# Two transformer layers: gated linear and softmax-free attention, plus squared-ReLU MLP

A Trainium2 kernel in Tile, and a series of changes to it. Each change is traced through the code, then its result is given.

The kernel carries 256 tokens of width 2048 through two layers, keeping the residual in four `xb` tiles and turning 128-by-128 blocks on PE into transposed operands. In the large weight products each fp32 factor is split into a high and a low part, three matmuls per product accumulate into PSUM banks tagged `m1` to `m8`, and some pairs of contraction tiles (`FAST`) use seven block products in place of eight. An opening part written as straight code loads the first gains and `xb[0]`, and it multiplies the first weight columns. The rest is recorded as `Plan.Piece` objects with engine, length and dependencies, then emitted by `plan.run` inside `tc.manual_schedule`, with holds that number the shared `act`, `t2`, `bank` and `norm` slots. Tracked reads and writes of tiles supply the waits between engines and DMAs.

## The inputs

The reference program's inputs, by name, type and shape:

~~~text
x: float32 [1, 256, 2048]
attn_norm: float32 [2, 2048]
w_in: float32 [2, 2048, 6160]
w_gate_up: float32 [2, 16, 512]
b_gate: float32 [2, 512]
gla_out_norm: float32 [2, 128]
sb_q_norm: float32 [2, 128]
sb_k_norm: float32 [2, 128]
sb_out_norm: float32 [2, 128]
w_o: float32 [2, 2048, 2048]
mlp_norm: float32 [2, 2048]
w_up: float32 [2, 2048, 8192]
w_down: float32 [2, 8192, 2048]
~~~

## The kernel

This version passes the check below. Parts that the changes do not touch are left out, as marked.

~~~python
import heapq
import math
from contextlib import ExitStack, nullcontext
import concourse.bass as bass
import concourse.tile as tile
from concourse import mybir
from concourse._compat import with_exitstack
from concourse.masks import make_identity
F32 = mybir.dt.float32
F32R = mybir.dt.float32r
BF16 = mybir.dt.bfloat16
AF = mybir.ActivationFunctionType
ALU = mybir.AluOpType
AX = mybir.AxisListType
P = 128
EPS = 1e-6
WARM0, WARM1 = 10, 5
T2 = 5
NORMS = 4
STEPS = [0, 0, 1, 1, 1, 2, 3, 1, 3, 2, 3, 3, 4, 4, 5, 5, 6, 5, 5, 6, 6, 6, 7, 7]
FAST = (1, 3, 5, 6)
ADDED = (2, 7)
ROWS = ("iv", "ik", "qk")
BIG = ("up", "down") + ROWS
ACTS = 17
DEPTH = 2
D = 2048
T = 256
NT = T // P
KT = D // P
DFF = 4 * D
H = 8
DK = 64
DV = 128
CHUNK = 64
RANK = 16
GATE_TAU = 16.0
NEG = -1e30
C_GQ, C_GK, C_GV, C_GG = 0, 512, 1024, 2048
C_LR = 3072
C_SQ, C_SK, C_SV = 3088, 4112, 5136
class Plan:
    GAP = 0.06
    SAME = {"DVE": 0.115, "ACT": 0.06}
    CALM = 0.5
    class Hold:
        def __init__(self, kind):
            self.kind = kind
            self.m = None
            self.left = 0
    class Piece:
        def __init__(self, engine, length, fn, deps, lag):
            self.engine, self.length, self.fn, self.lag = engine, length, fn, lag
            self.deps = deps
            self.users = []
            self.after = []
            self.apart = False
            self.takes = []
            self.frees = []
            self.gives = []
    def __init__(self):
        self.pieces = []
# ... lines 63 to 68 left out
    def add(self, engine, length, fn, *deps, lag=0.0):
        self.pieces.append(Plan.Piece(engine, length, fn, Plan.flat(deps), lag))
        return self.pieces[-1]
# ... lines 72 to 79 left out
    def release(self, hold, *pieces):
        for p in Plan.flat(pieces):
            p.frees.append(hold)
            hold.left += 1
    def run(self, stock):
        for p in self.pieces:
            p.deps = Plan.flat([p.deps, p.after])
# ... lines 87 to 89 left out
        for p in self.pieces:
            if p.engine == "PE":
                t += p.length
                p.due = t - p.length
        wait = {p: len(p.deps) for p in self.pieces}
        topo = [p for p in self.pieces if not p.deps]
        for p in topo:
# ... lines 97 to 202 left out
):
    nc = tc.nc
    PSUM = bass.MemoryType.PSUM
    uid = [0]
    def nm(s):
        uid[0] += 1
        return f"{s}_{uid[0]}"
    cpool = ctx.enter_context(tc.tile_pool(name="const", bufs=1, side="right"))
    xpool = ctx.enter_context(tc.tile_pool(name="resid", bufs=1, side="right"))
    apool = ctx.enter_context(tc.tile_pool(name="acts", bufs=ACTS))
    ppool = ctx.enter_context(tc.tile_pool(name="parts", bufs=4))
    wpool = ctx.enter_context(tc.tile_pool(name="weights", bufs=3, side="right"))
    tpool = ctx.enter_context(tc.tile_pool(name="temps", bufs=2, side="right"))
    spool = ctx.enter_context(tc.tile_pool(name="stats", bufs=6, side="right"))
    pools = {}
    scopes = {}
    def open_scope(space, **want):
# ... lines 220 to 222 left out
        for key, bufs in want.items():
            pools[key] = es.enter_context(
                tc.tile_pool(
                    name=nm(key), bufs=bufs, reuse_waits="tile",
                    **({"space": PSUM} if space == "psum" else {}),
                )
            )
    ctx.callback(lambda: [scopes.pop(k).close() for k in ("psum", "sbuf")])
    def act_tile(dt, shape=(P, 4, T)):
        return apool.tile(list(shape), dt, tag="act", name=nm("act"))
    def new_bank(m):
        return pools["m"].tile([P, 512], F32, tag=f"m{m}", name=nm(f"m{m}_"))
# ... lines 235 to 238 left out
    ATT = ("wg", "ident16", "mask16", "tri", "nones", "gmask", "reset", "v4", "lr", "lrT", "ha", "hh", "hl", "hA", "on", "dec", "S", "kdz", "kd", "eg")
    MLP = ("whi5", "dlo", "sxh", "sx", "ts", "raw2")
    MANUAL = {mybir.EngineType.PE, mybir.EngineType.DVE, mybir.EngineType.Activation}
    def tmp(tag, shape, dt=F32, bufs=2):
        pool = pools["att"] if tag in ATT else pools["mlp"] if tag in MLP else tpool
        return pool.tile(list(shape), dt, tag=tag, name=nm(tag), bufs=bufs)
    open_scope("psum", m=1)
    turn_of = [0]
    def t2_tile(hold=None, shape=(P, 512)):
        if hold is None:
            m = turn_of[0] = (turn_of[0] + 1) % T2
        else:
            m = hold.m
        return tpool.tile(list(shape), F32, tag=f"t2_{m}", name=nm("t"), bufs=1)
    def stat(n):
        return spool.tile([P, n], F32, tag=f"st{n}", name=nm("st"))
    def f32(ap):
        return ap.bitcast(F32)
    ident = cpool.tile([P, P], F32, name="ident")
    make_identity(nc, ident)
    kdz = {}
    kc = {}
    def new_kdz():
        kdz["t"] = tmp("kdz", [P, 3, 512], bufs=1)
        nc.gpsimd.memset(kdz["t"], 0.0)
    def build_constants(holds):
        for key, shape, dt in (
            ("ident16", (P, P), BF16), ("mask16", (P, P), BF16), ("tri", (P, P), F32R),
            ("nones", (P, P), F32R), ("gmask", (P, CHUNK), F32), ("reset", (P, T), F32),
        ):
            kc[key] = tmp(key, shape, dt, bufs=1)
# ... lines 270 to 295 left out
        nc.gpsimd.memset(reset, 1.0)
        nc.gpsimd.memset(
            reset.rearrange("p (n c) -> p n c", c=CHUNK)[:, :, 0:1], 0.0
        )
        new_kdz()
        kc["lrT"] = tmp("lrT", [RANK + 1, T], bufs=1)
        nc.gpsimd.memset(kc["lrT"], 1.0)
    NA = KT * DEPTH
    NB = NA + 4 * DEPTH
    graw = {}
    gcol = [cpool.tile([P, NA], F32, name="gcol_a"), cpool.tile([P, NB], F32, name="gcol_b")]
    cols = {}
    def load_gains(b, srcs, hold=None, queue=None):
        r = 0
        graw[b] = t2_tile(hold)[: (NA, NB)[b], :P]
        for key, src, n in srcs:
            (queue or nc.sync).dma_start(
                graw[b][r : r + DEPTH * n, :], src.rearrange("l (k p) -> (l k) p", p=P)
            )
            cols[key] = (b, r, n)
            r += DEPTH * n
    def turn_gains(b):
        n = (NA, NB)[b]
        pg = ps_tile()
        nc.tensor.transpose(pg[:, :n], graw[b], ident[:n, :n])
        return nc.vector.tensor_copy(gcol[b], pg[:, :n]).ins
    def gain(key, l, k=0):
        b, r0, n = cols[key]
        c = r0 + l * n + k
        return gcol[b][:, c : c + 1]
    def load_gate_up(l):
        kc["wg"] = tmp("wg", [RANK + 1, 512], bufs=1)
        nc.sync.dma_start(kc["wg"][0:RANK], w_gate_up[l])
        nc.sync.dma_start(kc["wg"][RANK : RANK + 1], b_gate[l : l + 1, :])
    gqk = cpool.tile([P, DEPTH], F32, name="gqk")
    def load_small(hold):
        load_gains(1, (
            ("sq", sb_q_norm, 1), ("sk", sb_k_norm, 1), ("mlp", mlp_norm, KT),
            ("gla", gla_out_norm, 1), ("so", sb_out_norm, 1),
        ), hold)
    def finish_small():
        turn_gains(1)
        rq, rk = cols["sq"][1], cols["sk"][1]
        nc.vector.scalar_tensor_tensor(
            gqk, gcol[1][:, rq : rq + DEPTH], 1.0 / math.sqrt(DV),
            gcol[1][:, rk : rk + DEPTH], ALU.mult, ALU.mult,
        )
    xb = [xpool.tile([P, NT, 512], F32, name=f"xb{n}") for n in range(4)]
    xv = x.rearrange("b (t p) d -> p (b t) d", p=P)
    ov = out.rearrange("b (t p) d -> p (b t) d", p=P)
    def load_x(n, parts=1):
        w = 512 // parts
        for i in range(parts):
            c = n * 512 + i * w
            nc.sync.dma_start(xb[n][:, :, i * w : (i + 1) * w], xv[:, :, c : c + w])
    clock = [0]
    held = []
    newest = {}
    def after(n, fn):
        held.append((clock[0] + n, fn))
    def tick():
        clock[0] += 1
        due = [h for h in held if h[0] <= clock[0]]
        for h in due:
            held.remove(h)
        with ExitStack() as es:
            for ins in newest.values():
                es.enter_context(tc.issue_after(ins))
            for h in due:
                h[1]()
    def inv_rms_parts(ss, n, width, own=None):
        y, t = own or (stat(n), stat(n))
        def mean():
            nc.vector.tensor_scalar(ss, ss, 1.0 / width, EPS, ALU.mult, ALU.add)
        def root():
            nc.scalar.activation(y, ss, AF.Ln)
            nc.scalar.activation(y, y, AF.Exp, scale=-0.5)
        def step():
            nc.vector.tensor_tensor(t, y, y, ALU.mult)
            nc.vector.scalar_tensor_tensor(t, t, -0.5, ss, ALU.mult, ALU.mult)
            nc.vector.scalar_tensor_tensor(y, t, 1.5, y, ALU.add, ALU.mult)
        return y, (mean, root, step)
    class Operand:
        def __init__(self, key):
            self.key = key
            self.t = {}
            self.x = {}
            self.holds = {}
        def pair(self, i):
            self.t[i] = act_tile(F32R, (P, 2, 2, T))
            return self.t[i]
        def parts(self, k):
            t = self.t[k // 2]
            return t[:, k % 2, 0, :], t[:, k % 2, 1, :]
        def both(self, k):
            return self.t[k // 2][:, k % 2].rearrange("p a t -> p (a t)")
    def fast(i):
        return i in FAST
    def forms(op, i, t, tag, hold):
        keep = tag is None
        e = []
        todo = []
        def sums():
            a11, a21, a12, a22 = (t[:, k, r * P : (r + 1) * P] for k in range(2) for r in range(2))
            n = 4 if keep else 3
            e.append(t2_tile(hold)[:, : n * P].rearrange("p (k c) -> p k c", c=P))
            s = e[0][:, 3, :] if keep else a21
            nc.vector.tensor_tensor(e[0][:, 2, :], a21, a11, ALU.subtract)
            nc.vector.tensor_tensor(s, a21, a22, ALU.subtract)
            nc.vector.tensor_tensor(e[0][:, 0, :], a11, s, ALU.subtract)
            nc.vector.tensor_tensor(e[0][:, 1, :], a12, e[0][:, 0, :], ALU.subtract)
        def high():
            if e:
                if keep:
                    op.x[i] = act_tile(F32R, (P, 4, 2, P))
                else:
                    op.x[i] = tmp(tag, [P, 3, 2, P], F32R, bufs=len(FAST))
                todo.append((op.x[i], e[0]))
            if i not in op.t:
                todo.append((op.pair(i), t))
            for d, src in todo:
                nc.scalar.activation(d[:, :, 0, :], src, AF.Copy)
        def low():
            for d, src in todo:
                nc.vector.tensor_tensor(d[:, :, 1, :], src, f32(d[:, :, 0, :]), ALU.subtract)
        return sums, high, low
# ... lines 422 to 424 left out
        def turn():
            pt = place()
            for j in range(2):
                for tt in range(NT):
                    c = (2 * h2 + j) * P
                    nc.tensor.transpose(
                        pt[:, j * T + tt * P : j * T + (tt + 1) * P],
                        xb[n][:, tt, c : c + P], ident,
                    )
            got.extend((pt[:, j * T : (j + 1) * T], gain(key, l, 2 * i + j)) for j in range(2))
# ... lines 435 to 452 left out
    turned0 = {}
    def norm_operand(op, n, key, l, between=None):
        both = [operand_parts(op, n, h2, key, l, ps_tile) for h2 in range(2)]
        got = None
        if between:
            for part in both:
                part[0]()
            got = between()
        for h2, (turn, high, low, scaled) in enumerate(both):
            i = 2 * n + h2
            if not between:
                turn()
            high()
            low()
            if fast(i):
                k = FAST.index(i)
                if k % 2 == 0:
                    turned0["t"] = act_tile(F32, (P, 2, 2, T))
                turned0[i] = turned0["t"][:, k % 2]
                after(1, lambda scaled=scaled, i=i: scaled(turned0[i]))
        return got
# ... lines 474 to 479 left out
    def new_ssq():
        return spool.tile([P, NT, 4], F32, tag="ssq", name=nm("ssq"), bufs=2)
    def wait_on_x(n):
        pw = ps_tile()
        for _ in range(n):
            nc.tensor.transpose(pw[:, :P], ident, ident)
    def weight_parts(w2d, r0, c0, kt, width, fine=False, halves=1, order=lambda k: None):
        full = 2048 // kt
        raw = wpool.tile([P, kt, full], F32, tag="raw", name=nm("raw"))
# ... lines 489 to 492 left out
        for s in range(2):
            hk = kt // 2
            hi = ppool.tile([P, hk, full], F32R, tag="whi", name=nm("whi"), bufs=4)
            lo = ppool.tile([P, hk, full], F32R, tag="wlo", name=nm("wlo"), bufs=4)
# ... lines 497 to 511 left out
            yield hi, lo
    def first_unit(op, w2d, c0, width, hooks, order):
        acc = [new_bank(m) for m in (5, 7)]
        ahead = None
        for i in range(4):
            def prep(i):
                return list(weight_parts(
                    w2d, 4 * i * P, c0, 4, width, fine=i < 1, halves=2,
                    order=lambda k: order(i, k),
                ))
            parts = ahead or prep(i)
            for s, (whi, wlo) in enumerate(parts):
                for j in range(2):
                    k = 4 * i + 2 * s + j
                    xh, xl = op.parts(k)
                    for tt in range(NT):
                        sl = slice(tt * P, (tt + 1) * P)
                        o = acc[tt][:, :width]
                        nc.tensor.matmul(o, xh[:, sl], whi[:, j, :width], start=k == 0, stop=False)
                        nc.tensor.matmul(o, xh[:, sl], wlo[:, j, :width], start=False, stop=False)
                        st["mm"] = nc.tensor.matmul(
                            o, xl[:, sl], whi[:, j, :width], start=False, stop=k == KT - 1
                        ).ins
                tick()
                if (i, s) in hooks:
                    hooks[(i, s)]()
                if s == 0 and i + 1 < 4:
                    ahead = prep(i + 1)
        return acc
    st = {}
    his = []
    hT = Operand("hT")
    ssq_first = new_ssq()
    load_gains(0, (("attn", attn_norm, KT),), queue=nc.scalar)
    nc.scalar.preload_act_table_set("natural_log_exp_and_others")
    load_x(0, parts=2)
    wait_on_x(WARM0)
    st["first"] = turn_gains(0)
    norm_operand(hT, 0, "attn", 0)
    wait_on_x(WARM1)
    hooks = {}
    def next_x(n):
        load_x(n)
        with tc.issue_after(st["mm"]):
            norm_operand(hT, n, "attn", 0)
    for n, when in ((1, (0, 0)), (2, (0, 1)), (3, (1, 1))):
        hooks[when] = lambda n=n: next_x(n)
    for n in range(4):
        after((3, 5, 6, 7)[n], lambda n=n: norm_squares(n, ssq_first))
    u0 = first_unit(
        hT, w_in[0], C_GV, 512, hooks,
        lambda i, k: his[4 * i + (3 if i else max(1, k))],
    )
# ... lines 565 to 568 left out
    LAND, ADD = 7.0, 6.0
    RING, LOWS, ADDS, RAWS = 5, 4, 2, 5
    DEEP = {"w": 3, "r": RAWS - 3, "p": 4, "q": RING - 4, "l": LOWS, "d": ADDS}
    plan = Plan()
    add, aside, take, release = plan.add, plan.aside, plan.take, plan.release
    free = {m: [] for m in range(1, 9)}
    banks = {}
# ... lines 576 to 580 left out
    def kept():
        return Plan.Hold("act")
    def slot(kind):
        got = slots[kind]
        before = got[-DEEP[kind]] if len(got) >= DEEP[kind] else []
        got.append([])
        return before, got[-1]
    def lazy(make):
        box = []
        def get():
            if not box:
                box.append(make())
            return box[0]
        return get
    def full_tile():
        return lazy(lambda: act_tile(F32, (P, NT, 512)))
    def combine(dst, a, b, op=ALU.add):
        nc.vector.tensor_tensor(dst, a, b, op)
    def vector(dst, a, b, *deps, op=ALU.add):
        return add("DVE", V1, lambda: combine(dst(), a(), b(), op), *deps)
    def squares(n, ss):
        p = add("ACT", 2 * A1, lambda: norm_squares(n, ss(), hold), x_done[n])
        hold = take("t2", p)
        release(hold, p)
        return p
    def norm_end(ss, *deps):
        box = {}
        def total():
            tot = stat(NT)
            box["rr"], box["parts"] = inv_rms_parts(tot, NT, D)
            nc.vector.tensor_reduce(tot, ss(), AX.X, ALU.add)
            box["parts"][0]()
        a = add("DVE", 0.3, total, *deps)
        b = add("ACT", 0.6, lambda: box["parts"][1](), a)
        box["done"] = add("DVE", 0.4, lambda: box["parts"][2](), b)
        return box
    class Unit:
        def __init__(self, l, kind, q=0, n2=0):
            self.l, self.kind, self.q, self.n2 = l, kind, q, n2
        def at(self, *key):
            return (self.kind, self.q, self.n2) == key
    def unit_order(u):
        if u.kind == "o":
            pairs = ((4, 5, 6, 7, 0, 1, 2, 3), (4, 5, 6, 0, 7, 1, 2, 3))[u.n2]
            return [j for j in pairs for _ in range(4 if j < 2 else 2)], (0, 1)
        return STEPS, FAST
    def added(u, j):
        return u.kind in BIG and j in ADDED
    def by_columns(u, j):
        return added(u, j) and j == unit_order(u)[0][-1]
    def step_banks(u, j, is_fast):
        if added(u, j) and not by_columns(u, j):
            return ((2, 4, 3, 8),) * 2
        return ((2, 3), (5, 7), (1, 6), (4,)) if is_fast else ((2, 4), (3, 8))
    def weights(u, i):
        if u.kind == "o":
            src = w_o[u.l][2 * i * P : (2 * i + 2) * P, u.n2 * 1024 : (u.n2 + 1) * 1024]
        elif u.kind == "up":
            c0 = u.q * 2048 + u.n2 * 1024
            src = w_up[u.l][2 * i * P : (2 * i + 2) * P, c0 : c0 + 1024]
        elif u.kind in ROWS:
            c0 = {"iv": C_SV, "ik": C_SK, "qk": C_GQ}[u.kind]
            src = w_in[u.l + 1][2 * i * P : (2 * i + 2) * P, c0 : c0 + 1024]
        else:
            r0 = u.q * 2048 + 2 * i * P
            src = w_down[u.l][r0 : r0 + 2 * P, u.n2 * 1024 : (u.n2 + 1) * 1024]
        return src.rearrange("(k p) n -> p k n", p=P)
    def raw_tile(kind):
        if kind == "r":
            return tmp("raw2", [P, 2, 1024], bufs=2)
        return wpool.tile([P, 2, 1024], F32, tag="raw", name=nm("raw"))
    def load(u, i):
# ... lines 653 to 655 left out
        def fn():
            box.append(raw_tile(kind))
            dst, src = box[0], weights(u, i)
            if by_columns(u, i):
                for c in range(2):
                    nc.sync.dma_start(
                        dst[:, c, :].rearrange("p (k n) -> p k n", k=2),
                        src[:, :, c * 512 : (c + 1) * 512],
# ... lines 664 to 670 left out
    def parts(src, readers, deps, n=2, by_dma=False, view=None, cols=None):
# ... lines 672 to 682 left out
        def high():
            box["h"] = (
                tmp("whi5", [P, 2, 512], F32R, bufs=1) if kind == "q"
                else ppool.tile([P, 2, 512], F32R, tag="whi", name=nm("whi"), bufs=4)
            )
            nc.scalar.activation(view(box["h"]), src(), AF.Copy)
        def low():
            box["l"] = ppool.tile([P, 2, 512], F32R, tag="wlo", name=nm("wlo"), bufs=LOWS)
# ... lines 691 to 694 left out
        def add_weights():
            nc.gpsimd.dma_start(f32(box["l"]), src(), accum_op=ALU.add)
# ... lines 697 to 712 left out
    sums13 = []
    def steps(u, op, j, is_fast, r, ld, readers):
        def blk(k, tt):
            sl = slice(tt * P, (tt + 1) * P)
# ... lines 717 to 719 left out
        def row(k):
            return r()[:, k, :].rearrange("p (c n) -> p c n", c=2)
# ... lines 722 to 738 left out
        def w(k, c):
            return lambda: r()[:, k, c * 512 : (c + 1) * 512]
        def first():
            box["13"] = tmp("ts", [P, 2, 512], bufs=1)
            ends = r().rearrange("p k (c n) -> p (k c) n", c=2)[:, ::3, :]
            combine(box["13"], ends, w(0, 1)().unsqueeze(1).to_broadcast([P, 2, 512]))
        box = {}
        t13 = add("DVE", V2, first, ld, sums13[-1] if sums13 else [], opened["mlp"])
        t2 = vector(w(0, 1), lambda: box["13"][:, 0, :], w(1, 1), t13)
        sums13.append([])
        low = parts(lambda: row(1), readers, ld)
        yield low, [(2, [(blk(1, 0), 0)]), (3, [(ext(1), 1)])]
        t4 = vector(w(1, 0), w(0, 1), w(1, 0), t2, low[1:3])
        readers.extend((t13, t2, t4))
        yield parts(lambda: box["13"], sums13[-1], t13), [
            (5, [(ext(3) if u.kind in ROWS else blk(0, 1), 0)]), (7, [(ext(2), 1)]),
        ]
        yield parts(lambda: row(0), readers, t2), [
            (1, [(blk(0, 0), 0)]), (6, [(ext(0), 1)]),
        ]
        yield parts(lambda: w(1, 0)().unsqueeze(1), readers, t4, 1), [
            (4, [(blk(1, 1), 0)]),
        ]
    def product(m, blocks, box, begin, end):
        if begin:
            banks[m] = new_bank(m)
        for i, (a, c) in enumerate(blocks):
            ah, al = a()
            h, lo = box["h"][:, c], box["l"][:, c]
            o = banks[m]
            nc.tensor.matmul(o, ah, h, start=begin and i == 0, stop=False)
            nc.tensor.matmul(o, ah, lo, start=False, stop=False)
            nc.tensor.matmul(o, al, h, start=False, stop=end and i + 1 == len(blocks))
    def bk(m):
        return lambda: banks[m]
    def made(op, i, get, tag, first, *source):
        box, holds = [], []
        is_fast = fast(i) if op.key != "mixed" else i < 2
        def part(k):
            if not box:
                box.extend(forms(op, i, get(), tag, holds[0] if holds else None))
            box[k]()
        e = add("DVE", 1.25, lambda: part(0), first) if is_fast else first
        b = add(
            "ACT", A1 * (2 if is_fast else 1), lambda: part(1), e,
            opened["mlp"] if is_fast and tag else [],
        )
        if is_fast and tag is None:
            op.holds["x", i] = take("act", b)
        if ("t", i) not in op.holds:
            op.holds["t", i] = take("act", b)
        low = add("DVE", 1.1 if is_fast else V1, lambda: part(2), b)
        if is_fast:
            holds.append(take("t2", e))
        for hold in (*holds, *source):
            release(hold, low)
        return e, low
    def turned(n, h2, m, op, key, l, tag):
        turn, high, low, scaled = operand_parts(op, n, h2, key, l, lambda: new_bank(m))
        i = 2 * n + h2
        a = add("PE", 4 * TR, turn, x_done[n], free[m])
        if fast(i):
            box = []
            b = add("ACT", A1, lambda: box.append(scaled(hold=hold)), a)
            hold = take("t2", b)
            free[m] = [b]
            return made(op, i, lambda: box[0], tag, b, hold)[1]
        b = add("ACT", A1, high, a)
        op.holds["t", i] = take("act", b)
        c = add("DVE", 1.0, low, b)
        free[m] = [b, c]
        return c
    def down_tail(u):
# ... lines 812 to 817 left out
        def dw():
            return box["w"]
        def copy():
            box["w"] = t2_tile(box["hold"])
            nc.scalar.activation(box["w"], banks[1], AF.Copy)
        def sums(p):
            c = add("ACT", A1, copy, p[1])
            box["hold"] = take("t2", c)
# ... lines 826 to 851 left out
    def up_tail(u):
# ... lines 853 to 861 left out
        def new_dw():
            box["w"] = t2_tile(box["hold"])
            combine(box["w"], banks[6], box[0][:, 0, :], ALU.subtract)
        def sums(p):
            c = add("ACT", A1, copy, p[1])
            holds.update((h, take("act", c)) for h in range(2))
# ... lines 868 to 890 left out
        def turn(h):
            op = up.setdefault((u.l, u.q), Operand("up"))
            for i, m in enumerate(((5, 7), (1, 6))[h]):
                def turn_one(i=i, m=m):
                    pt = box["p", h, i] = new_bank(m)
                    for j in range(2):
                        for tt in range(NT):
                            c = (2 * i + j) * P
                            nc.tensor.transpose(
                                pt[:, j * T + tt * P : j * T + (tt + 1) * P],
                                box[h][:, tt, c : c + P], ident,
                            )
                def square(i=i):
                    box["t", h, i] = t2_tile(box["hold", h, i], (P, 2, T))
                    nc.scalar.activation(
                        box["t", h, i].rearrange("p j t -> p (j t)"),
                        box["p", h, i], AF.Square,
                    )
                a = add("PE", 4 * TR, turn_one, box["r", h], free[m])
                release(holds[h], a)
                sq = add("ACT", A1, square, a, box.get("sq"))
                box["hold", h, i] = take("t2", sq)
                box["sq"] = sq
                free[m] = [sq]
                pair = 4 * u.n2 + 2 * h + i
                done["down", u.q, pair] = made(
                    op, pair, lambda i=i: box["t", h, i], "sx", sq, box["hold", h, i]
                )[1]
# ... lines 919 to 968 left out
    def narrow(l, c0, w, ms):
        per = 8 if w == 256 else 4
        lds = []
        for i in range(KT // per):
            box = []
            def fn(i=i, box=box):
                box.append(raw_tile("w").rearrange("p a (b n) -> p (a b) n", b=per // 2))
                src = w_in[l][per * i * P : per * (i + 1) * P, c0 : c0 + w]
                nc.sync.dma_start(box[0][:, :, :w], src.rearrange("(k p) n -> p k n", p=P))
            before, readers = slot("w")
            piece = add("SP", 2.9, fn, lag=LAND)
            piece.after = before
            lds.append((box, piece, readers))
        hk = per // 2
        op = hN
        def view(t):
            return t.rearrange("p a (b n) -> p (a b) n", b=hk // 2)[:, :, :w]
        def mul(tt, m, box, i, k):
            if k == 0:
                banks[m] = new_bank(m)
            xh, xl = op.parts(k)
            sl = slice(tt * P, (tt + 1) * P)
            h, lo = view(box["h"])[:, i], view(box["l"])[:, i]
            o = banks[m][:, :w]
            nc.tensor.matmul(o, xh[:, sl], h, start=k == 0, stop=False)
            nc.tensor.matmul(o, xh[:, sl], lo, start=False, stop=False)
            nc.tensor.matmul(o, xl[:, sl], h, start=False, stop=k == KT - 1)
        p = {}
        for g, (raw, ld, readers) in enumerate(lds):
            for s in range(2):
                box, h, lo, users = parts(
                    lambda s=s, raw=raw: raw[0][:, hk * s : hk * (s + 1), :w],
                    readers, ld, view=view, cols=hk * w,
                )
                for i in range(hk):
                    k = per * g + hk * s + i
                    for tt, m in enumerate(ms):
                        p[tt] = add(
                            "PE", 3 * (0.013 + w * 4.17e-4),
                            lambda a=(tt, m, box, i, k): mul(*a),
                            h, lo, free[m] if k == 0 else [],
                        )
                        for tile_users in users:
                            tile_users.append(p[tt])
                        if (c0, k % 2) == (C_GG + 512, 1):
                            release(op.holds["t", k // 2], p[tt])
        return p
    def core(engine, length, fn, *deps, lag=0.0):
        p = add(engine, length, fn, *deps, opened["att"], lag=lag)
        using["att"].append(p)
        return p
# ... lines 1020 to 1023 left out
    def into_bank(length, fn, *deps):
        box = {}
        def run():
            box["ps"] = new_bank(box["hold"].m)
            fn(box["ps"])
        p = between(length, run, *deps)
        box["hold"] = take("bank", p)
        return p, (lambda: box["ps"]), box["hold"]
    def into(m):
        def place(length, fn, *deps):
            box = {}
            def run():
                box["ps"] = new_bank(m)
                fn(box["ps"])
            return aside(length, run, *deps, free[m]), (lambda: box["ps"]), m
        return place
    def done_with(place, *pieces):
        if isinstance(place, int):
            free[place] = list(pieces)
        else:
            release(place, *pieces)
    def norm_tile(key, hold, n):
        tile_ = spool.tile([P, 8], F32, tag=f"{key}{hold.m}", name=nm("st"), bufs=1)
        return tile_[:, :n]
    def inv_rms(ss, n, width, hold, *deps):
        box = {}
        def mean():
            own = norm_tile("ny", hold, n), norm_tile("nt", hold, n)
            box["rr"], box["parts"] = inv_rms_parts(ss(), n, width, own)
            box["parts"][0]()
        a = core("DVE", 0.16, mean, *deps)
        b = core("ACT", 0.42, lambda: box["parts"][1](), a)
        return (lambda: box["rr"]), core("DVE", 0.72, lambda: box["parts"][2](), b)
    def mul_heads(dst, src, rr, nh):
        nc.vector.tensor_tensor(
            dst.rearrange("p (h d) -> p h d", d=P),
            src.rearrange("p (h d) -> p h d", d=P),
            rr.unsqueeze(2).to_broadcast([P, nh, P]),
            ALU.mult,
        )
    def heads_norm(rows, w, *deps):
        nh = w // P
        slot_hold = Plan.Hold("norm")
        ss = lazy(lambda: norm_tile("ns", slot_hold, len(rows) * nh))
        got = []
        for i, (row, dep) in enumerate(rows):
            hold = Plan.Hold("t2")
            sq = lazy(lambda hold=hold: t2_tile(hold))
            def square(row=row, sq=sq):
                nc.scalar.activation(sq()[:, :w], row(), AF.Square)
            def total(i=i, sq=sq):
                nc.vector.tensor_reduce(
                    ss()[:, i * nh : (i + 1) * nh],
                    sq()[:, :w].rearrange("p (h d) -> p h d", d=P), AX.X, ALU.add,
                )
            a = core("ACT", 0.2 + w * 8.3e-4, square, dep, *deps)
            a.takes.append(hold)
            got.append(core("DVE", 0.14 + w * 1.06e-3, total, a, got))
            release(hold, got[-1])
        got[0].takes.append(slot_hold)
        rr, ready = inv_rms(ss, len(rows) * nh, P, slot_hold, got)
        muls = [
            core(
                "DVE", 0.15 + w * 1.06e-3,
                lambda i=i, row=row: mul_heads(row(), row(), rr()[:, i * nh : (i + 1) * nh], nh),
                ready,
            )
            for i, (row, _) in enumerate(rows)
        ]
        release(slot_hold, muls)
        return muls
    def heads_turn(nat, h, dst, h0, scale, *deps):
        def turn(pt):
            for j in range(2):
                for tt in range(NT):
                    nc.tensor.transpose(
                        pt[:, j * T + tt * P : j * T + (tt + 1) * P],
                        nat()[:, tt, (h + j) * P : (h + j + 1) * P], ident,
                    )
        a, pt, hold = into_bank(4 * TR, turn, *deps)
        def copy():
            nc.scalar.activation(
                dst()[:, h0 : h0 + 2, :], pt().rearrange("p (h t) -> p h t", t=T), AF.Copy,
                scale=1.0 if scale is None else scale(),
            )
        b = core("ACT", 0.68, copy, a)
        release(hold, b)
        return a, b
    was_used = {}
    def scores(qT, kT, h, *deps):
# ... lines 1114 to 1133 left out
        W = 3 * T
# ... lines 1135 to 1155 left out
        def low():
            z["hl"] = tmp("hl", [P, W], F32R, bufs=1)
            nc.vector.tensor_tensor(z["hl"], z["ha"], f32(z["hh"]), ALU.subtract)
        def sums():
            for part in (z["hl"], z["hh"]):
                p0, p1 = part[:, : 2 * T], part[:, 2 * T :]
# ... lines 1162 to 1169 left out
        def weigh():
            A = z["hA"] = tmp("hA", [P, W], bufs=1)
# ... lines 1172 to 1205 left out
    def normed(po, hold, o, *deps):
        a = core("ACT", 0.6, lambda: nc.scalar.activation(o(), po(), AF.Copy), *deps)
        release(hold, a)
        return a, heads_norm([(o, a)], 512)
    def to_operand(op, i, o, gcol, turn_in, *deps, sums=False):
        def turn(pt):
            for b in range(4):
                nc.tensor.transpose(
                    pt[:, b * P : (b + 1) * P], o()[:, b * P : (b + 1) * P], ident
                )
        box = {}
        a, pt, hold = turn_in(4 * TR, turn, *deps)
        def s():
            return pt().rearrange("p (h t) -> p h t", t=T)
        def scaled():
            box["t"] = t2_tile(box["hold"], (P, 2, T))
            nc.scalar.activation(box["t"], s(), AF.Copy, scale=gcol())
        def high():
            nc.scalar.activation(op.pair(i)[:, :, 0, :], s(), AF.Copy, scale=gcol())
        def low():
            d = op.t[i]
            nc.vector.scalar_tensor_tensor(
                d[:, :, 1, :], s(), gcol(), f32(d[:, :, 0, :]), ALU.mult, ALU.subtract
            )
        if sums:
            b = add("ACT", 0.68, scaled, a)
            box["hold"] = take("t2", b)
            done_with(hold, b)
            done["o", 0, i] = made(op, i, lambda: box["t"], "sx", b, box["hold"])[1]
            return a
        b = add("ACT", 0.68, high, a)
        op.holds["t", i] = take("act", b)
        c = done["o", 0, i] = add("DVE", 0.75, low, b)
        done_with(hold, b, c)
        using["att"].extend((b, c))
        return a
    def attend(l):
# ... lines 1243 to 1292 left out
        def copies(dst, ms, p, c, w, hold_key, *deps):
# ... lines 1294 to 1303 left out
            return out
        def rows(nat, c, w, deps):
            return [
                ((lambda tt=tt: nat()[:, tt, c : c + w]), deps[tt]) for tt in range(NT)
            ]
# ... lines 1309 to 1346 left out
            def turn(plr):
                for tt in range(NT):
                    nc.tensor.transpose(
                        plr[:RANK, tt * P : (tt + 1) * P], got["lr"][:, tt, :], ident
                    )
# ... lines 1352 to 1360 left out
        def gates(b, *deps):
# ... lines 1362 to 1420 left out
            return d, r, k
        def turn_qk(src, b, ready, *deps):
            def turn(pt):
                for j in range(2):
                    for tt in range(NT):
                        c = (2 * b + j) * P
                        nc.tensor.transpose(
                            pt[:, j * T + tt * P : j * T + (tt + 1) * P],
                            src()[:, tt, c : c + P], ident,
                        )
# ... lines 1431 to 1472 left out
                def turn(pk, tt=tt):
                    for e in range(4):
                        nc.tensor.transpose(
                            pk[:, e * P : (e + 1) * P],
                            got["kd"]()[:, e, tt * P : (tt + 1) * P], ident,
                        )
# ... lines 1479 to 1486 left out
        def gla_pair(e, v, vc, *deps):
# ... lines 1488 to 1511 left out
            def carry():
                S = box["S"] = tmp("S", [P, 3, P], bufs=2)
# ... lines 1514 to 1572 left out
        def gate(g, y, done_of, hold):
            ends = []
            for tt in range(NT):
# ... lines 1576 to 1578 left out
                def logs(gx=gx, box=box, th=th):
                    box.append(t2_tile(th))
                    nc.scalar.activation(box[0], gx(), AF.Abs)
                    nc.scalar.activation(box[0], box[0], AF.Exp, scale=-1.0)
                    nc.scalar.activation(box[0], box[0], AF.Ln, bias=1.0)
                def least(gx=gx, box=box):
                    nc.vector.scalar_tensor_tensor(
                        box[0], gx(), 0.0, box[0], ALU.min, ALU.subtract
                    )
                a = add("ACT", 3 * 0.62, logs, done_of[tt], done_of)
                a.takes.append(th)
                b = add("DVE", 0.68, least, a)
                c = add(
                    "ACT", 0.62, lambda box=box: nc.scalar.activation(box[0], box[0], AF.Exp), b,
                )
                ends.append(add(
                    "DVE", 0.68, lambda gx=gx, box=box: combine(gx(), gx(), box[0], ALU.mult), c,
                ))
                release(th, ends[-1])
            for hp in range(2):
                e = 2 * g + hp
                o, muls, ohold = ons[e]
                def gated(o=o, hp=hp):
                    o4 = o().rearrange("p (h t d) -> p h t d", h=2, t=NT)
                    for tt in range(NT):
                        c = hp * 2 * P
                        nc.vector.tensor_tensor(
                            o4[:, :, tt, :], o4[:, :, tt, :],
                            y()[:, tt, c : c + 2 * P].rearrange("p (h d) -> p h d", d=P),
                            ALU.mult,
                        )
                a = add("DVE", 0.85, gated, ends, muls)
                release(hold, a)
                release(ohold, to_operand(
                    mixed, e, o, lambda: gain("gla", l), into((5, 7)[hp]), a, sums=e < 2
                ))
        for (kind, g), bs in zip(kinds, ms):
            p = narrow(l, c0[kind] + 512 * g, wide.get(kind, 512), bs)
            if kind == "ua":
                def low_rank(tt, m):
                    if tt == 0:
                        got["lr"] = tmp("lr", [P, NT, RANK], bufs=1)
                    nc.vector.tensor_scalar(
                        got["lr"][:, tt, :], banks[m][:, :RANK], rst(tt), None, ALU.mult
                    )
                lr = []
                for tt, m in enumerate(bs):
                    lr = [core("DVE", 0.23, lambda tt=tt, m=m: low_rank(tt, m), p[tt], norm["done"], lr)]
                qa = copies(nat["a"], bs, p, (0, RANK), 2 * P, "a")
                for tt, m in enumerate(bs):
# ... lines 1629 to 1680 left out
    R = {l: {} for l in range(DEPTH)}
# ... lines 1682 to 1693 left out
    def copy_first(tt):
        nc.scalar.activation(gv0[:, tt, :], u0[tt], AF.Copy)
# ... lines 1696 to 1698 left out
    free[5], free[7] = [gv_done[0]], [gv_done[1]]
    hN = hT
    for k, i in enumerate(FAST):
        e, done["in", 0, i] = made(hT, i, lambda i=i: turned0[i], None, before[-2])
        release(turned_holds[k // 2], e)
    def run_units(units, was):
        after_tail = None
        for u in units:
            tail = (down_tail if u.kind in ("o", "down") else up_tail)(u)
            start = len(plan.pieces)
            big_unit(u, was, tail, after_tail)
            using["mlp"].extend(plan.pieces[start:])
            was, after_tail = u, tail
            if u.at("o", 0, 1):
                ss = lazy(new_ssq)
                R[u.l]["up"] = norm_end(ss, [squares(n, ss) for n in range(4)])
            if u.at("down", 3, 1) and u.l + 1 < DEPTH:
                ss = lazy(new_ssq)
                R[u.l + 1]["in"] = norm_end(ss, [squares(n, ss) for n in range(4)])
    run_units([Unit(-1, k) for k in ROWS], None)
    for l in range(DEPTH):
        mixed, hm = Operand("mixed"), Operand("hm")
        attend(l)
        for m in (2, 4, 3, 8):
            free[m] = opened["mlp"]
        using["mlp"] = []
        units = [Unit(l, "o", 0, n2) for n2 in range(2)]
        units += [Unit(l, k, q, n2) for q in range(4) for k in ("up", "down") for n2 in range(2)]
        if l + 1 < DEPTH:
            hN = Operand("hT")
            units += [Unit(l, k) for k in ROWS]
        run_units(units, None)
    with tc.manual_schedule(engines=MANUAL):
        plan.run({"bank": [], "act": range(ACTS - 11), "t2": range(T2), "norm": range(NORMS)})
_INS = [
    "x", "attn_norm", "w_in", "w_gate_up", "b_gate", "gla_out_norm", "sb_q_norm",
    "sb_k_norm", "sb_out_norm", "w_o", "mlp_norm", "w_up", "w_down",
]
_OUTS = [((1, 256, 2048), "float32")]
def build(shapes):
    import concourse.bacc as _bacc
    import numpy as _np
    from concourse import mybir as _mybir
    nc = _bacc.Bacc("TRN2", target_bir_lowering=False, num_devices=1)
    args = []
    for name in _INS:
        shape, dtype = shapes[name]
        args.append(
            nc.dram_tensor(
# ... lines 1748 to 1750 left out
    for i, (shape, dtype) in enumerate(_OUTS):
        dt = _mybir.dt.from_np(_np.dtype(dtype))
        args.append(nc.dram_tensor(f"out_{i}_dram", shape, dt, kind="ExternalOutput").ap())
    with tile.TileContext(nc) as tc:
        trunk_kernel(tc, *args)
    return nc
# ... lines 1757 to 1764 left out
~~~

## The check

Each version is built for the chip and then run in the instruction-level simulator with its race detector on. The run must end, and the outputs must be finite and agree with the reference within bounds. A version can fail by a data race (a PSUM bank conflict among them), a semaphore race, a deadlock, NaN or inf, wrong values, a read of memory that it has not written, or a refusal by the build. The simulator fills memory that was never written with NaN and refuses most reads of bytes that still belong to an earlier tile. Tile gives a tile its slot at its first write; tiles of one tag take their slots in the order in which the code first writes them, while other ready work may be reordered; a deadlock over slots is found when the kernel is built.

## Change 1, to the kernel above

~~~diff
--- before.py
+++ after.py
@@ -14,7 +14,7 @@
 AX = mybir.AxisListType
 P = 128
 EPS = 1e-6
-WARM0, WARM1 = 10, 5
+WARM0, WARM1 = 8, 13
 T2 = 5
 NORMS = 4
 STEPS = [0, 0, 1, 1, 1, 2, 3, 1, 3, 2, 3, 3, 4, 4, 5, 5, 6, 5, 5, 6, 6, 6, 7, 7]
~~~

The change lowers `WARM0` from 10 to 8 and raises `WARM1` from 5 to 13, the counts of identity transposes that the two `wait_on_x` calls issue. Two things are to be checked: whether every reader of `xb[0]` and `graw[0]` is ordered behind its DMA by a tracked dependency rather than by these counts, and whether the `pw` bank from `ps_tile` is released for the tiles that follow.

`load_x(0, parts=2)` issues two DMAs that write columns 0–255 and 256–511 of `xb[0]`, and `turn` reads `xb[n][:, tt, c : c + P]` with `c` from 0 to 384. `graw[0]` is written by the DMA in `load_gains` and read by `nc.tensor.transpose(pg[:, :n], graw[b], ident[:n, :n])`. In both cases the writer is traced before the reader on the same tile, so a read-after-write edge puts a wait for the DMA's completion ahead of the transpose. `wait_on_x` reads only `ident` and writes only `pw`. Its count sets how long PE is kept busy and stands in neither chain.

`pw = ps_tile()` is outside the loop, so each call takes one tile, whether the loop turns 8 or 13 times. Every transpose overwrites the same `pw[:, :P]`, 512 bytes of a 2 KiB bank, and nothing reads it. The tile's release depends on its accessors, here 8 and then 13 PE transposes. Each needs only `ident` and the bank already held, none needs a later tile, so the bank is handed on.

Verdict: it passes the check.

Result: the version passed the check.

## Change 2, to the kernel above

~~~diff
--- before.py
+++ after.py
@@ -309,7 +309,7 @@
         r = 0
         graw[b] = t2_tile(hold)[: (NA, NB)[b], :P]
         for key, src, n in srcs:
-            (queue or nc.sync).dma_start(
+            nc.sync.dma_start(
                 graw[b][r : r + DEPTH * n, :], src.rearrange("l (k p) -> (l k) p", p=P)
             )
             cols[key] = (b, r, n)
~~~

The change makes `load_gains` issue its DMAs on `nc.sync` always, so the first gain load leaves the `nc.scalar` queue and the `queue` argument is accepted but unused. Two things are to be checked: whether the transpose in `turn_gains(0)` still waits for the DMA into `graw[0]`, and whether the `t2_tile` slot behind `graw[0]` stays unclaimed until that transpose has read it.

The first call passes one triple, `("attn", attn_norm, KT)`, so one plain DMA writes rows 0 to 31 of `graw[0]`: `DEPTH * n` is 2 × 16, which equals `NA`. `turn_gains(0)` reads those 32 rows by `nc.tensor.transpose(pg[:, :n], graw[b], ident[:n, :n])`. The edge comes from the tile, not from the queue that carries the write. The transpose waits for the full completion count of that DMA, and the Trainium skill's page "DMA: Bandwidth & Descriptors" states that this full count means all data has landed. The later call in `load_small` passed no queue and was on `nc.sync` already.

`t2_tile(None)` steps `turn_of` from 0 to 1, so `graw[0]` has tag `t2_1` with `bufs=1`, free at that point, and the DMA is its first write. The four other unnumbered calls take the other tags, since `T2` is 5, and the next tile of that tag is one that a hold numbers. Its first write must wait for the release of `graw[0]`, which depends on both the DMA and the transpose. The transpose needs only `ident`, its own PSUM tile and the DMA, so no circle forms.

Verdict: it passes the check.

Result: the version passed the check.

## Change 3, on top of change 1

~~~diff
--- before.py
+++ after.py
@@ -20,6 +20,11 @@
 STEPS = [0, 0, 1, 1, 1, 2, 3, 1, 3, 2, 3, 3, 4, 4, 5, 5, 6, 5, 5, 6, 6, 6, 7, 7]
 FAST = (1, 3, 5, 6)
 ADDED = (2, 7)
+STEPSO = [4, 5, 0, 5, 4, 6, 6, 0, 0, 1, 0, 1, 1, 7, 2, 1, 7, 3, 2, 3]
+STEPSP = [4, 4, 0, 0, 0, 5, 0, 1, 1, 5, 1, 1, 6, 2, 6, 2, 3, 2, 3, 3, 3, 2, 7, 7]
+FASTO = (0, 1, 2, 3)
+FASTO0 = (0, 1)
+ADDEDO = (5, 7)
 ROWS = ("iv", "ik", "qk")
 BIG = ("up", "down") + ROWS
 ACTS = 17
@@ -254,6 +259,7 @@
         return spool.tile([P, n], F32, tag=f"st{n}", name=nm("st"))
     def f32(ap):
         return ap.bitcast(F32)
+    nc.scalar.preload_act_table_set("natural_log_exp_and_others")
     ident = cpool.tile([P, P], F32, name="ident")
     make_identity(nc, ident)
     kdz = {}
@@ -305,11 +311,11 @@
     graw = {}
     gcol = [cpool.tile([P, NA], F32, name="gcol_a"), cpool.tile([P, NB], F32, name="gcol_b")]
     cols = {}
-    def load_gains(b, srcs, hold=None, queue=None):
+    def load_gains(b, srcs, hold=None):
         r = 0
         graw[b] = t2_tile(hold)[: (NA, NB)[b], :P]
         for key, src, n in srcs:
-            (queue or nc.sync).dma_start(
+            nc.sync.dma_start(
                 graw[b][r : r + DEPTH * n, :], src.rearrange("l (k p) -> (l k) p", p=P)
             )
             cols[key] = (b, r, n)
@@ -542,12 +548,10 @@
     his = []
     hT = Operand("hT")
     ssq_first = new_ssq()
-    load_gains(0, (("attn", attn_norm, KT),), queue=nc.scalar)
-    nc.scalar.preload_act_table_set("natural_log_exp_and_others")
     load_x(0, parts=2)
+    load_gains(0, (("attn", attn_norm, KT),))
     wait_on_x(WARM0)
-    st["first"] = turn_gains(0)
-    norm_operand(hT, 0, "attn", 0)
+    st["first"] = norm_operand(hT, 0, "attn", 0, lambda: turn_gains(0))
     wait_on_x(WARM1)
     hooks = {}
     def next_x(n):
@@ -621,11 +625,10 @@
             return (self.kind, self.q, self.n2) == key
     def unit_order(u):
         if u.kind == "o":
-            pairs = ((4, 5, 6, 7, 0, 1, 2, 3), (4, 5, 6, 0, 7, 1, 2, 3))[u.n2]
-            return [j for j in pairs for _ in range(4 if j < 2 else 2)], (0, 1)
+            return (STEPSO, STEPSP)[u.n2], (FASTO0, FASTO)[u.n2]
         return STEPS, FAST
     def added(u, j):
-        return u.kind in BIG and j in ADDED
+        return j in (ADDEDO if u.kind == "o" else ADDED)
     def by_columns(u, j):
         return added(u, j) and j == unit_order(u)[0][-1]
     def step_banks(u, j, is_fast):
@@ -773,7 +776,7 @@
         return lambda: banks[m]
     def made(op, i, get, tag, first, *source):
         box, holds = [], []
-        is_fast = fast(i) if op.key != "mixed" else i < 2
+        is_fast = i in (FASTO if op.key == "mixed" else FAST)
         def part(k):
             if not box:
                 box.extend(forms(op, i, get(), tag, holds[0] if holds else None))
@@ -1610,7 +1613,7 @@
                 a = add("DVE", 0.85, gated, ends, muls)
                 release(hold, a)
                 release(ohold, to_operand(
-                    mixed, e, o, lambda: gain("gla", l), into((5, 7)[hp]), a, sums=e < 2
+                    mixed, e, o, lambda: gain("gla", l), into((5, 7)[hp]), a, sums=e in FASTO
                 ))
         for (kind, g), bs in zip(kinds, ms):
             p = narrow(l, c0[kind] + 512 * g, wide.get(kind, 512), bs)
~~~

The change gives the `o` units their own step orders, fast pairs and added pairs, and reorders the opening loads, table preload and gain transpose. Two things are to be checked: whether in `STEPSO` and `STEPSP` each fast pair's `ts` tile is read before the next pair's `first` needs its single slot, and whether `norm_operand` has `gcol[0]` written and enough `ps_tile` banks when `turn_gains` runs between its turns.

The second step of a fast pair reads the single `ts` tile, and the next pair's `t13` depends on `sums13[-1]`. In `STEPSP`, second entries of pairs 0, 1, 2 stand at 3, 8, 15, and first entries of pairs 1, 2, 3 at 7, 13, 16. In `STEPSO` they stand at 7 and 9. `norm_operand` runs both turns, then `turn_gains(0)`, then `high()`, so `gcol[0]` is written before it is read. Short banks would stop the build and change no number.

The operand decides. `sums=e in FASTO` sends pairs 0–3 of `mixed` through `made` with tag `"sx"`. There `keep` is False, so `s` is `a21`, and `nc.vector.tensor_tensor(s, a21, a22, ALU.subtract)` overwrites it before `high` splits `t` into `op.pair(i)`.

Fast steps want that difference as `blk(0, 1)`. For `n2` 0, however, `FASTO0` is `(0, 1)`, and `STEPSO` gives pairs 2 and 3 two plain steps on banks `((2, 4), (3, 8))`. Tokens 128–255 get (a21 − a22)·b11 + a22·b21 in columns 0–511, short by a22·b11, and are short by a22·b12 in columns 512–1023. Columns 0–1023 of their `o` product enter the residual wrong.

Verdict: it gives wrong values.

Result: the version gave wrong values.

~~~text
output 0 (1, 256, 2048): relative error 3.213e-01 (under 2e-2 is asked for); farthest at (0, 229, 218): -8.341192245483398 for 5.852563858032227
~~~
